# A change to a kernel

A Trainium2 kernel in raw Bass. Each change is traced through the code before it is run; then its result is given, and at the end why.

## The inputs

From the reference program:

~~~python
D_MODEL = 1024
BATCH = 1
SEQ = 256
DEPTH = 2
N_EVEN = (DEPTH + 1) // 2
N_ODD = DEPTH // 2
EPS = 1e-6
GRID_W = 64
MEM_LEN = 256
MEM_HEADS = 4
MEM_HEAD_DIM = 64
MEM_WIDTH = MEM_HEADS * MEM_HEAD_DIM
NA_HEADS = 12
NA_HEAD_DIM = 64
NA_WIDTH = NA_HEADS * NA_HEAD_DIM
NA_WIN_ROWS = 8
NA_WIN_COLS = 16
NA_QBLOCK = 16
NA_BAND = 32
GLA_HEADS = 4
GLA_DK = 96
GLA_DV = 192
GLA_KW = GLA_HEADS * GLA_DK
GLA_VW = GLA_HEADS * GLA_DV
GLA_GATE_RANK = 16
GLA_GATE_NORM = 16.0
GLA_CHUNK = 64
D_FF = 2816
N_EXPERTS = 8
TOP_K = 2
D_FF_EXPERT = 3584
MOE_BLOCK = 256
MIX_WIDTH = NA_WIDTH + MEM_WIDTH
EVEN_IN = 3 * NA_WIDTH + MEM_WIDTH
ODD_IN = 2 * GLA_KW + 2 * GLA_VW + 2 * GLA_GATE_RANK + MEM_WIDTH
kernel_name = "hybrid_natten_gla_moe_encoder"
_drawn_inputs = setup_inputs
def setup_inputs(seed: int = 0) -> dict:
    key = jax.random.key(seed)
    ks = iter(jax.random.split(key, 32))
    D = D_MODEL
    def nrm(shape, scale):
        return scale * jax.random.normal(next(ks), shape, jnp.float32)
    def gain(shape):
        return 1.0 + nrm(shape, 0.02)
    return {
        "x": nrm((BATCH, SEQ, D), 1.0),
        "mem": nrm((BATCH, MEM_LEN, D), 1.0),
        "even_norm1": gain((N_EVEN, D)),
        "even_w_in": nrm((N_EVEN, D, EVEN_IN), D ** -0.5),
        "even_rpb": nrm((N_EVEN, NA_HEADS, 2 * NA_WIN_ROWS - 1, 2 * NA_WIN_COLS - 1), 0.2),
        "even_w_out": nrm((N_EVEN, MIX_WIDTH, D), MIX_WIDTH ** -0.5),
        "even_norm2": gain((N_EVEN, D)),
        "even_w_gate": nrm((N_EVEN, D, D_FF), D ** -0.5),
        "even_w_up": nrm((N_EVEN, D, D_FF), D ** -0.5),
        "even_w_down": nrm((N_EVEN, D_FF, D), D_FF ** -0.5),
        "odd_norm1": gain((N_ODD, D)),
        "odd_w_in": nrm((N_ODD, D, ODD_IN), D ** -0.5),
        "odd_w_gk_fwd": nrm((N_ODD, GLA_GATE_RANK, GLA_KW), GLA_GATE_RANK ** -0.5),
        "odd_b_gk_fwd": nrm((N_ODD, GLA_KW), 0.1),
        "odd_w_gk_bwd": nrm((N_ODD, GLA_GATE_RANK, GLA_KW), GLA_GATE_RANK ** -0.5),
        "odd_b_gk_bwd": nrm((N_ODD, GLA_KW), 0.1),
        "odd_g_norm": gain((N_ODD, GLA_DV)),
        "odd_w_out": nrm((N_ODD, MIX_WIDTH, D), MIX_WIDTH ** -0.5),
        "odd_norm2": gain((N_ODD, D)),
        "odd_w_router": nrm((N_ODD, D, N_EXPERTS), D ** -0.5),
        "odd_w_gate": nrm((N_ODD, N_EXPERTS, D, D_FF_EXPERT), D ** -0.5),
        "odd_w_up": nrm((N_ODD, N_EXPERTS, D, D_FF_EXPERT), D ** -0.5),
        "odd_w_down": nrm((N_ODD, N_EXPERTS, D_FF_EXPERT, D), D_FF_EXPERT ** -0.5),
        "mem_norm": gain((D,)),
        "w_mem_kv": nrm((D, 2 * MEM_WIDTH), D ** -0.5),
        "final_norm": gain((D,)),
    }
def setup_inputs(seed=0):
    import zlib
    import numpy as np
    out = dict(_drawn_inputs(seed))
    spreads = {}
    factors = {'even_norm1': 2.964,
     'odd_b_gk_fwd': 17.678,
     'mem_norm': 8.0,
     'final_norm': 21.973,
     'even_norm2': 5.982,
     'odd_w_gk_fwd': 7.024,
     'odd_w_gk_bwd': 8.0,
     'odd_b_gk_bwd': 8.0,
     'odd_g_norm': 59.508,
     'odd_norm2': 8.0,
     'odd_norm1': 2.762}
    for name, (base, spread) in spreads.items():
        noise = np.random.default_rng([zlib.crc32(name.encode()), seed]).standard_normal(out[name].shape)
        drawn = base * np.exp(spread * noise) if base else spread * noise
        out[name] = __import__('jax').numpy.asarray(drawn.astype(out[name].dtype))
    for name, factor in factors.items():
        out[name] = (out[name] * factor).astype(out[name].dtype)
    return out
~~~

## The kernel

This version passes the check below. Parts that the changes do not touch are left out, as marked.

~~~python
from contextlib import ExitStack
import concourse.bass as bass
from concourse import mybir
ALU = mybir.AluOpType
ACT = mybir.ActivationFunctionType
F32 = mybir.dt.float32
F32R = mybir.dt.float32r
I32 = mybir.dt.int32
AX_X = mybir.AxisListType.X
P = 128
D = 1024
T = 256
TT = T // P
KD = D // P
EPS = 1e-6
HEAD = 64
NA_HEADS, MEM_HEADS = 12, 4
GRID_W = 64
ROWS = T // GRID_W
RPB_R, RPB_C = 15, 31
DR0 = 5
NDR = 6
GH, DK, DV = 4, 96, 192
KW, VW = GH * DK, GH * DV
CH = 64
NCH = T // CH
RANK = 16
D_FF = 2816
E = 8
FE = 3584
NEG = -1e30
RAW = 6
CUT = 3
SLOT = 2048
FF_W = 256
FF_N = D_FF // FF_W
FC = 512
NC = FE // FC
UNIT_SLOTS = 6 * NC
UNIT_LAND = 16 * UNIT_SLOTS // RAW
MAX_UNITS = E + 3
UCOLS = MAX_UNITS + 1
# ... lines 43 to 45 left out
S_FF = S_OUT0 + N_OUT
S_IN1 = S_FF + N_FF
S_OUT1 = S_IN1 + N_IN1
S_MOE = S_OUT1 + N_OUT
IN1_COLS = [(0, KW), (KW, KW)] + [(2 * KW + 384 * i, 384) for i in range(4)] + [(2 * KW + 2 * VW, 2 * RANK + 256)]
def slot_width(n):
    return 4 * IN1_COLS[(n - S_IN1) // 2][1] if S_IN1 <= n < S_OUT1 else SLOT
def ff_slot(kind, c):
    if kind == "down":
        return S_FF + (3 * (c + 1) + 1 if c + 1 < FF_N else 3 * FF_N - 1)
    return S_FF + (0 if c == 0 else 3 * c - 1) + (1 if kind == "up" else 0)
def mix_tile(item):
    return item // 2 if item < 16 else 6 + (item - 16) // 2
# ... lines 59 to 64 left out
    def put(name, a):
        full = np.zeros((P, a.shape[1]), np.float32)
        full[: a.shape[0]] = a
        col[name] = (sum(x.shape[1] for x in parts), a.shape[1])
        parts.append(full)
# ... lines 70 to 82 left out
def moe_slot(kind, c, half):
    if kind == "down":
        return (4 + 6 * c + 4 if c + 1 < NC else 4 + 6 * c) + half
    base = 0 if c == 0 else 4 + 6 * (c - 1)
    return base + (2 if kind == "up" else 0) + half
def build(nc, col, tables, x, mem, gains, rpb, gate_aug, g_norm, router, mem_kv, even_in, even_out,
          even_gate, even_up, even_down, odd_in, odd_out, exp_gate, exp_up, exp_down, out):
    with ExitStack() as ctx:
        def sb(name, shape, dt=F32):
            return ctx.enter_context(nc.sbuf_tensor(name, shape, dt))
        def sem(name):
            return ctx.enter_context(nc.semaphore(name))
        ps = ctx.enter_context(nc.psum_tensor("ps", [P, 8, 512], F32))
# ... lines 96 to 100 left out
        xt_hi = sb("xt_hi", [P, KD, T], F32R)
        xt_lo = sb("xt_lo", [P, KD, T], F32R)
# ... lines 103 to 112 left out
        stat = sb("stat", [P, 20, 2, 3])
        gnb = sb("gnb", [P, DV])
        rt_sb = sb("rt_sb", [P, KD, E])
        unit_i = sb("unit_i", [P, 4], I32)
        states = sb("states", [P, 2, 3, DV])
        ARENA = 13660
        arena = sb("arena", [P, ARENA])
        top = [0]
        def take(n):
            a = top[0]
            top[0] += n
            assert top[0] <= ARENA, top[0]
            return arena[:, a:a + n]
        def const(name, rows=P):
            a, n = col[name]
            return cst[0:rows, a:a + n]
        ident, iota = const("ident"), const("iota")
        qkT = take(14 * T).rearrange("p (i t) -> p i t", t=T)
        v0 = take(TT * 768).rearrange("p (t n) -> p t n", t=TT)
        bias = take(NA_HEADS * NDR * GRID_W).rearrange("p (x c) -> p x c", c=GRID_W)
        s_a = take(2 * 2 * T).rearrange("p (b t m) -> p b t m", b=2, t=2)
        pT_a = take(2 * 2 * T).rearrange("p (b j q) -> p b j q", b=2, j=2)
        rp_a = take(NA_HEADS * RPB_R).rearrange("p (h r) -> p h r", r=RPB_R)
        mem_sb = arena[:, 0:TT * D].rearrange("p (t d) -> p t d", t=TT)
# ... lines 137 to 152 left out
        gss = take(3 * 2 * GH).rearrange("p (x n) -> p x n", x=3)
        junk = arena[:, qe_at - 2 * DV:qe_at].rearrange("p (b n) -> p b n", b=2)
        top[0] = qe_at
        s_b = take(2 * 2 * T).rearrange("p (b t m) -> p b t m", b=2, t=2)
        pT_b = take(2 * 2 * T).rearrange("p (b j q) -> p b j q", b=2, j=2)
        top[0] = ke_at
        gk_w = take(2 * KW)
        zT = take(2 * T).rearrange("p (d t) -> p d t", d=2)
# ... lines 161 to 167 left out
        pick = take(TT * P).rearrange("p (t s) -> p t s", t=TT)
        pick_w = take(TT * P).rearrange("p (t s) -> p t s", t=TT)
        pick_wT = take(TT * P).rearrange("p (t s) -> p t s", t=TT)
        u_slot = take(TT * UCOLS).rearrange("p (t u) -> p t u", t=TT)
        u_wt = take(TT * UCOLS).rearrange("p (t u) -> p t u", t=TT)
        unit_f = take(4)
        r_at = top[0]
        gx_hi, gx_lo = xt_hi[:, :, 0:P], xt_lo[:, :, 0:P]
        top[0] = r_at
        def by_expert():
            return take(TT * E).rearrange("p (t e) -> p t e", t=TT)
# ... lines 179 to 184 left out
        def STATE_PS(d, k):
            bank, place = ((0, 0), (1, 0), (0, 1))[k] if d == 0 else ((1, 1), (2, 0), (5, 0))[k]
            return ps[0:DK, bank, DV * place:DV * (place + 1)]
        landed = [sem(f"landed_{r}") for r in range(RAW)]
        hi_ready, lo_ready, slot_done = sem("hi_ready"), sem("lo_ready"), sem("slot_done")
        tables_in, rpb_in, mem_in, x_in, gain_in = (
            sem("tables_in"), sem("rpb_in"), sem("mem_in"), sem("x_in"), sem("gain_in"))
        gnorm_in, router_in, gate_w_in, stored = (
            sem("gnorm_in"), sem("router_in"), sem("gate_w_in"), sem("stored"))
# ... lines 194 to 200 left out
        scores_done, scores_max, probs_exp, probs_ready, probs_turned, probsT_ready, heads_done = (
            sem("scores_done"), sem("scores_max"), sem("probs_exp"), sem("probs_ready"),
            sem("probs_turned"), sem("probsT_ready"), sem("heads_done"))
# ... lines 204 to 216 left out
            sem("state_done"), sem("states_ready"), sem("at_done"), sem("at_ready"), sem("o_done"),
            sem("o_copied"), sem("o_squared"), sem("o_ms"), sem("o_rstd"), sem("o_ready"))
        sgn_ready, o_turned = sem("sgn_ready"), sem("o_turned")
        dve_own = sem("dve_own")
        logits_done, gap_ready, gap_exp, masks_ready, ranks_done, units_ready = (
            sem("logits_done"), sem("gap_ready"), sem("gap_exp"), sem("masks_ready"),
            sem("ranks_done"), sem("units_ready"))
        silu_ready, hid_ready, hid_turned, hT_hi_ready, hT_lo_ready = (
            sem("silu_ready"), sem("hid_ready"), sem("hid_turned"), sem("hT_hi_ready"), sem("hT_lo_ready"))
        pick_ready, pick_turned, pickT_ready, gathered, gx_hi_ready, gx_lo_ready = (
            sem("pick_ready"), sem("pick_turned"), sem("pickT_ready"), sem("gathered"),
            sem("gx_hi_ready"), sem("gx_lo_ready"))
        y_ready_a, y_ready_v, scattered, h_added = (
            sem("y_ready_a"), sem("y_ready_v"), sem("scattered"), sem("h_added"))
        kp = "(k p) n -> p k n"
        block = ctx.enter_context(nc.Block())
        @block.sync
        def _(sp):
            def put(n, src):
                if n >= RAW:
                    sp.wait_ge(lo_ready, n - RAW + 1)
                k, width = src.shape[1], src.shape[2]
                sp.dma_start(raw[:, n % RAW, 0:k * width].rearrange("p (k n) -> p k n", k=k),
                             src).then_inc(landed[n % RAW], 16)
            def halves(n, w, c0, width):
                for half in range(2):
                    put(n + half, w.rearrange(kp, p=P)[:, 4 * half:4 * half + 4, c0:c0 + width])
            def next_gain(i):
                if i >= 1:
                    sp.wait_ge(xn_ready, 2 * i)
                sp.dma_start(gain[:], gains[i:i + 1, :].partition_broadcast(P)).then_inc(gain_in, 16)
            sp.dma_start(cst[:], tables).then_inc(tables_in, 16)
            sp.dma_start(rp_a[0:RPB_C], rpb).then_inc(rpb_in, 16)
            sp.dma_start(mem_sb, mem.rearrange("(t p) d -> p t d", p=P)).then_inc(mem_in, 16)
            next_gain(0)
            sp.dma_start(h[:], x.rearrange("(t p) d -> p t d", p=P)).then_inc(x_in, 16)
            halves(0, mem_kv, 0, 512)
            sp.dma_start(rt_sb[:], router.rearrange(kp, p=P)).then_inc(router_in, 16)
            sp.dma_start(gnb[:], g_norm.partition_broadcast(P)).then_inc(gnorm_in, 16)
            halves(S_IN0, even_in, 0, 512)
            next_gain(1)
# ... lines 258 to 308 left out
        def _(act):
            cut = [0]
            def high_to(last):
                while cut[0] <= last:
                    n = cut[0]
                    w = slot_width(n)
                    act.wait_ge(landed[n % RAW], 16 * (n // RAW + 1))
                    if n >= CUT:
                        act.wait_ge(slot_done, n - CUT + 1)
                    act.activation(w_hi[:, n % CUT, 0:w], raw[:, n % RAW, 0:w], ACT.Copy).then_inc(hi_ready, 1)
                    cut[0] += 1
            def products(n):
                high_to(n + CUT)
                act.wait_ge(slot_done, n + 1)
            def norm(i, src):
                if i >= 1:
                    act.wait_ge(turned, 4 * min(i, 5))
                for t in range(TT):
                    act.activation(xn[:, t, :], src[:, t, :], ACT.Square,
                                   accum_out=ss[:, 2 * i + t:2 * i + t + 1]).then_inc(sumsq_ready, 1)
            def turned_high(i):
                for b in range(4):
                    act.wait_ge(turned, 4 * i + b + 1)
                    act.activation(xt_hi[:, 2 * b:2 * b + 2, :],
                                   ps[:, b, :].rearrange("p (k t) -> p k t", k=2),
                                   ACT.Copy).then_inc(xt_hi_ready, 1)
            def attention(first, n, s, pT):
                for step in range(n + 2):
                    if step < n:
                        i = first + step
                        act.wait_ge(scores_max, i + 1)
                        for t in range(2):
                            act.activation(s[:, i % 2, t, :], s[:, i % 2, t, :], ACT.Exp,
                                           bias=stat[:, i, t, 0:1],
                                           accum_out=stat[:, i, t, 1:2]).then_inc(probs_exp, 1)
                    if 1 <= step <= n:
                        i = first + step - 1
                        act.wait_ge(probs_turned, i + 1)
                        if step >= 3:
                            act.wait_ge(heads_done, i - 1)
                        act.activation(pT[:, i % 2].rearrange("p j q -> p (j q)"), ps[:, 2 + i % 2, :],
                                       ACT.Copy).then_inc(probsT_ready, 1)
                    if step >= 2 and step % 2 == 1:
                        i = first + step - 2
                        act.wait_ge(heads_done, i + 1)
                        act.activation(xt_hi[:, mix_tile(i), :], ps[:, 4 + i // 2 % 2, 0:T],
                                       ACT.Copy).then_inc(mix_hi, 1)
# ... lines 356 to 463 left out
            def gather_high(v):
                for b in range(2):
                    act.wait_ge(gathered, v * 2 + (b + 1))
                    act.activation(gx_hi[:, 4 * b:4 * b + 4, :],
                                   ps[:, 2 + b, :].rearrange("p (k t) -> p k t", k=4),
                                   ACT.Copy).then_inc(gx_hi_ready, 1)
# ... lines 470 to 472 left out
            with act.Fori(0, n_more + E) as u:
                done = [CUT]
                def high_unit(last):
                    while done[0] <= last:
                        n = S_MOE + done[0]
                        act.wait_ge(landed[n % RAW], u * UNIT_LAND + 16 * (n // RAW + 1))
                        act.wait_ge(slot_done, u * UNIT_SLOTS + (n - CUT + 1))
                        act.activation(w_hi[:, n % CUT, :], raw[:, n % RAW, :], ACT.Copy).then_inc(hi_ready, 1)
                        done[0] += 1
                def unit_products(j):
                    high_unit(j + CUT)
                    act.wait_ge(slot_done, u * UNIT_SLOTS + (S_MOE + j + 1))
                def hT_high(i):
                    act.wait_ge(hid_turned, u * NC + (i + 1))
                    if i >= 2:
                        act.wait_ge(slot_done, u * UNIT_SLOTS + (S_MOE + moe_slot("down", i - 2, 1) + 1))
                    act.activation(hT_hi[:, i % 2, :], ps[:, 4, :], ACT.Copy).then_inc(hT_hi_ready, 1)
                for c in range(NC):
                    unit_products(moe_slot("gate", c, 1))
                    if c >= 2:
                        act.wait_ge(hid_ready, u * NC + (c - 1))
                    act.activation(silu_sb[:, c % 2, :], ps[:, 2 * (c % 2), :], ACT.Silu).then_inc(silu_ready, 1)
                    if c >= 1:
                        hT_high(c - 1)
                    if c == 4:
                        act.wait_ge(pick_turned, u + 1)
                        act.activation(pick_wT.rearrange("p t s -> p (t s)"), ps[:, 7, 0:2 * P],
                                       ACT.Copy).then_inc(pickT_ready, 1)
                high_unit(moe_slot("down", NC - 2, 1) + CUT)
                hT_high(NC - 1)
                gather_high(u + 1)
                unit_products(moe_slot("down", NC - 1, 1))
                act.activation(y_sb[:, 0:512], ps[:, 5, :], ACT.Copy).then_inc(y_ready_a, 1)
            act.wait_ge(h_added, (n_more + E) * 4)
            norm(5, h)
        @block.gpsimd
        def _(pool):
            nc.gpsimd.memset(mhalf[:], -0.5).then_inc(half_ready, 1)
            pool.wait_ge(half_ready, 1)
            def inverse_root(i):
                pool.wait_ge(ms_ready, i + 1)
                pool.tensor_tensor(rstd[:, 2 * i:2 * i + 2], ms[:, 2 * i:2 * i + 2], mhalf[:, 0:2],
                                   ALU.pow).then_inc(rstd_ready, 1)
            for i in range(4):
                inverse_root(i)
            pool.wait_ge(ff_added, 4)
            nc.gpsimd.memset(zT[0:32], 1.0).then_inc(zT_ones, 1)
            pool.wait_ge(turned, 16)
            nc.gpsimd.memset(at, 0.0).then_inc(at_zeroed, 1)
            pool.wait_ge(o_ms, 1)
            pool.tensor_tensor(gss[:, 2, :], gss[:, 1, :], mhalf[:], ALU.pow).then_inc(o_rstd, 1)
            for i in range(4, 6):
                inverse_root(i)
        @block.vector
        def _(dve):
            cut = [0]
            own = [0]
            def mark(ins):
                ins.then_inc(dve_own, 1)
                own[0] += 1
            def settle():
                dve.wait_ge(dve_own, own[0])
            def low_to(last):
                while cut[0] <= last:
                    n = cut[0]
                    w = slot_width(n)
                    dve.wait_ge(hi_ready, n + 1)
                    dve.tensor_tensor(w_lo[:, n % CUT, 0:w], raw[:, n % RAW, 0:w],
                                      w_hi[:, n % CUT, 0:w].bitcast(F32), ALU.subtract).then_inc(lo_ready, 1)
                    cut[0] += 1
            def products(n):
                low_to(n + CUT)
                dve.wait_ge(slot_done, n + 1)
            def norm(i, src):
                dve.wait_ge(sumsq_ready, 2 * i + 2)
                dve.tensor_scalar(ms[:, 2 * i:2 * i + 2], ss[:, 2 * i:2 * i + 2], 1.0 / D, EPS,
                                  ALU.mult, ALU.add).then_inc(ms_ready, 1)
                dve.wait_ge(gain_in, 16 * (i + 1))
                dve.wait_ge(rstd_ready, i + 1)
                for t in range(TT):
                    dve.scalar_tensor_tensor(xn[:, t, :], src[:, t, :], rstd[:, 2 * i + t:2 * i + t + 1], gain[:],
                                             ALU.mult, ALU.mult).then_inc(xn_ready, 1)
            def turned_low(i):
                for b in range(4):
                    dve.wait_ge(xt_hi_ready, 4 * i + b + 1)
                    dve.tensor_tensor(xt_lo[:, 2 * b:2 * b + 2, :],
                                      ps[:, b, :].rearrange("p (k t) -> p k t", k=2),
                                      xt_hi[:, 2 * b:2 * b + 2, :].bitcast(F32),
                                      ALU.subtract).then_inc(xt_lo_ready, 1)
            def attention(first, n, s, pairs0):
                pairs = pairs0
                for step in range(n + 2):
                    if step < n:
                        i = first + step
                        dve.wait_ge(scores_done, i + 1)
                        if step >= 2:
                            dve.wait_ge(probs_turned, i - 1)
                        for t in range(2):
                            src = ps[:, i % 2, T * t:T * (t + 1)]
                            if i < NA_HEADS:
                                x0 = i * NDR + 2 - 2 * t
                                mark(dve.scalar_tensor_tensor(
                                    s[:, i % 2, t, :], src, float(HEAD) ** -0.5,
                                    bias[:, x0:x0 + ROWS, :].rearrange("p x c -> p (x c)"), ALU.mult, ALU.add))
                            else:
                                mark(dve.tensor_scalar(s[:, i % 2, t, :], src, float(HEAD) ** -0.5, None, ALU.mult))
                        settle()
                        dve.tensor_reduce(stat[:, i, :, 0], s[:, i % 2], AX_X, ALU.max,
                                          negate=True).then_inc(scores_max, 1)
                    if 1 <= step <= n:
                        i = first + step - 1
                        dve.wait_ge(probs_exp, 2 * i + 2)
                        mark(dve.reciprocal(stat[:, i, :, 2], stat[:, i, :, 1]))
                        settle()
                        for t in range(2):
                            dve.tensor_scalar(s[:, i % 2, t, :], s[:, i % 2, t, :], stat[:, i, t, 2:3], None,
                                              ALU.mult).then_inc(probs_ready, 1)
                    if step >= 2 and step % 2 == 1:
                        i = first + step - 2
                        pairs += 1
                        dve.wait_ge(mix_hi, pairs)
                        dve.tensor_tensor(xt_lo[:, mix_tile(i), :], ps[:, 4 + i // 2 % 2, 0:T],
                                          xt_hi[:, mix_tile(i), :].bitcast(F32), ALU.subtract).then_inc(mix_lo, 1)
            def add_out(slot0):
                for c in range(2):
                    products(slot0 + 2 * c + 1)
                    for t in range(TT):
                        hs = h[:, t, 512 * c:512 * (c + 1)]
                        dve.tensor_tensor(hs, hs, ps[:, 4 + 2 * c + t, :], ALU.add).then_inc(out_added, 1)
# ... lines 602 to 608 left out
                    const("col_mask")[:, 7 * g:7 * g + n].unsqueeze(1).broadcast_to([P, 72, n]),
                    ALU.add).then_inc(bias_ready, 1)
            norm(0, mem_sb)
            turned_low(0)
            low_to(1)
            norm(1, h)
            products(1)
# ... lines 616 to 743 left out
            def over_t(a, n=E):
                return a.unsqueeze(1).broadcast_to([P, TT, n])
            def over_e(a):
                return a.unsqueeze(2).broadcast_to([P, TT, E])
            def first_of_largest(src, m, cand, idx, onehot):
                mark(dve.tensor_reduce(m, src, AX_X, ALU.max))
                settle()
                mark(dve.tensor_tensor(cand, src, over_e(m), ALU.is_equal))
                settle()
                mark(dve.scalar_tensor_tensor(cand, cand, -100.0, over_t(i8), ALU.mult, ALU.add))
                settle()
                mark(dve.tensor_reduce(idx, cand, AX_X, ALU.min))
                settle()
                mark(dve.tensor_tensor(onehot, cand, over_e(idx), ALU.is_equal))
                settle()
# ... lines 759 to 783 left out
                                          r_mask, ALU.add, ALU.mult))
            settle()
            mark(dve.tensor_scalar(u_slot[:, :, 0:E], r_cand, -1.0, None, ALU.add))
            mark(dve.tensor_scalar(r_over, ps[:, 1, TT * E:TT * E + E], float(P), None, ALU.is_gt))
            settle()
            mark(dve.tensor_tensor_scan(r_number, const("ones")[:, 0:E], r_over, 0.0, ALU.mult, ALU.add))
            settle()
# ... lines 791 to 803 left out
            mark(dve.tensor_copy(unit_f[:, 0:1], r_number[:, E - 1:E]))
            settle()
            dve.tensor_copy(unit_i[:], unit_f).then_inc(units_ready, 1)
            def build_picks(v):
                for t in range(TT):
                    place, wt = u_slot[:, t, bass.ds(v, 1)], u_wt[:, t, bass.ds(v, 1)]
                    dve.tensor_scalar(pick[:, t, :], iota, place, None, ALU.is_equal).then_inc(pick_ready, 1)
                    dve.tensor_scalar(pick_w[:, t, :], iota, place, wt, ALU.is_equal, ALU.mult
                                      ).then_inc(pick_ready, 1)
            def gather_low(v):
                for b in range(2):
                    dve.wait_ge(gx_hi_ready, v * 2 + (b + 1))
                    dve.tensor_tensor(gx_lo[:, 4 * b:4 * b + 4, :],
                                      ps[:, 2 + b, :].rearrange("p (k t) -> p k t", k=4),
                                      gx_hi[:, 4 * b:4 * b + 4, :].bitcast(F32), ALU.subtract
                                      ).then_inc(gx_lo_ready, 1)
            build_picks(0)
            gather_low(0)
            dve.wait_ge(units_ready, 1)
            n_more = dve.value_load(unit_i[0:1, 0:1], min_val=0, max_val=3)
            with dve.Fori(0, n_more + E) as u:
                done = [CUT]
                def low_unit(last):
                    while done[0] <= last:
                        n = S_MOE + done[0]
                        dve.wait_ge(hi_ready, u * UNIT_SLOTS + (n + 1))
                        dve.tensor_tensor(w_lo[:, n % CUT, :], raw[:, n % RAW, :],
                                          w_hi[:, n % CUT, :].bitcast(F32), ALU.subtract).then_inc(lo_ready, 1)
                        done[0] += 1
                def unit_products(j):
                    low_unit(j + CUT)
                    dve.wait_ge(slot_done, u * UNIT_SLOTS + (S_MOE + j + 1))
                def hT_low(i):
                    dve.wait_ge(hT_hi_ready, u * NC + (i + 1))
                    dve.tensor_tensor(hT_lo[:, i % 2, :], ps[:, 4, :], hT_hi[:, i % 2, :].bitcast(F32),
                                      ALU.subtract).then_inc(hT_lo_ready, 1)
                for c in range(NC):
                    if c >= 1:
                        low_unit(moe_slot("gate", c, 1) + CUT)
                        hT_low(c - 1)
                    unit_products(moe_slot("up", c, 1))
                    dve.wait_ge(silu_ready, u * NC + (c + 1))
                    dve.tensor_tensor(hid[:, c % 2, :], silu_sb[:, c % 2, :], ps[:, 2 * (c % 2) + 1, :],
                                      ALU.mult).then_inc(hid_ready, 1)
                    if c == 5:
                        dve.wait_ge(pick_turned, u + 1)
                        build_picks(u + 1)
                low_unit(moe_slot("down", NC - 2, 1) + CUT)
                hT_low(NC - 1)
                gather_low(u + 1)
                unit_products(moe_slot("down", NC - 1, 1))
                dve.tensor_copy(y_sb[:, 512:1024], ps[:, 6, :]).then_inc(y_ready_v, 1)
                for q in range(4):
                    hs = h[:, q // 2, 512 * (q % 2):512 * (q % 2) + 512]
                    dve.wait_ge(scattered, u * 4 + (q + 1))
                    dve.tensor_tensor(hs, hs, ps[:, q, :], ALU.add).then_inc(h_added, 1)
            norm(5, h)
        @block.tensor
        def _(pe):
            def mul3(dst, a, b, start, stop):
                pe.matmul(dst, a[0], b[0], start=start, stop=False)
                pe.matmul(dst, a[0], b[1], start=False, stop=False)
                return pe.matmul(dst, a[1], b[0], start=False, stop=stop)
            def slot(n, k):
                w = slot_width(n)
                return [a[:, n % CUT, 0:w].rearrange("p (k n) -> p k n", k=k) for a in (w_hi, w_lo)]
            def part(pair, *idx):
                return [a[(slice(None),) + idx] for a in pair]
            xt = (xt_hi, xt_lo)
            hT = (hT_hi, hT_lo)
            def turn(i):
                for t in range(TT):
                    pe.wait_ge(xn_ready, 2 * i + t + 1)
                    for k in range(KD):
                        o = T * (k % 2) + P * t
                        ins = pe.transpose(ps[:, k // 2, o:o + P], xn[:, t, P * k:P * (k + 1)], ident)
                        if t == 1 and k % 2 == 1:
                            ins.then_inc(turned, 1)
            def project(n0, groups, width):
                for half in range(2):
# ... lines 884 to 886 left out
                    for dst, form, tok, cols in groups:
                        for k4 in range(4):
# ... lines 889 to 893 left out
                            ins = mul3(dst, a, b, k == 0, k == KD - 1)
                    ins.then_inc(slot_done, 1)
            all_t = slice(0, T)
            tok = [slice(P * t, P * (t + 1)) for t in range(TT)]
            def attention(first, n, pT, q_of, k_of, v_of, pairs0):
                for step in range(n + 2):
                    if step < n:
                        i = first + step
                        r = slice(HEAD * (i % 2), HEAD * (i % 2) + HEAD)
                        if step >= 2:
                            pe.wait_ge(scores_max, i - 1)
                        for t in range(TT):
                            ins = pe.matmul(ps[:, i % 2, T * t:T * (t + 1)], q_of(i)[r, tok[t]], k_of(i)[r, :],
                                            start=True, stop=True)
                        ins.then_inc(scores_done, 1)
                    if 1 <= step <= n:
                        i = first + step - 1
                        pe.wait_ge(probs_ready, 2 * i + 2)
                        if step >= 3:
                            pe.wait_ge(probsT_ready, i - 1)
                        s = s_a if first == 0 else s_b
                        for t in range(TT):
                            for j in range(2):
                                o = T * j + P * t
                                ins = pe.transpose(ps[:, 2 + i % 2, o:o + P], s[:, i % 2, t, P * j:P * (j + 1)],
                                                   ident)
                        ins.then_inc(probs_turned, 1)
                    if step >= 2:
                        i = first + step - 2
                        r = slice(HEAD * (i % 2), HEAD * (i % 2) + HEAD)
                        pe.wait_ge(probsT_ready, i + 1)
                        if step >= 6 and i % 2 == 0:
                            pe.wait_ge(mix_lo, pairs0 + (i - first) // 2 - 1)
                        for j in range(2):
                            ins = pe.matmul(ps[r, 4 + i // 2 % 2, 0:T], v_of(i, j), pT[:, i % 2, j, :],
                                            start=(j == 0), stop=(j == 1))
                        ins.then_inc(heads_done, 1)
# ... lines 931 to 976 left out
            def project_out(slot0):
                for c in range(2):
                    project(slot0 + 2 * c, [(ps[:, 4 + 2 * c + t, :], "by token", tok[t], slice(0, 512))
                                            for t in range(TT)], 512)
# ... lines 981 to 1063 left out
            def state_products(i):
                for d in range(2):
                    for k in range(3):
                        n = k if d == 0 else 3 - k
                        r = slice(CH * (n % 2), CH * (n % 2) + CH)
                        ins = pe.matmul(STATE_PS(d, k), kdt[r, d, n // 2, DK * i:DK * (i + 1)],
                                        v1[r, n // 2, DV * i:DV * (i + 1)], start=True, stop=True)
                ins.then_inc(state_done, 1)
            def chunk_products(i):
                for t in range(TT):
                    for half in range(2):
                        o = T * i + P * t + CH * half
                        for d in range(2):
                            c0 = P * d + CH * t
                            ins = pe.matmul(ps[CH * half:CH * half + CH, 3 + i % 2, c0:c0 + CH],
                                            ke[0:DK, d, o:o + CH], qe[0:DK, d, o:o + CH], start=True, stop=True)
                ins.then_inc(at_done, 1)
# ... lines 1081 to 1116 left out
            project_out(S_OUT1)
            turn(4)
            pe.wait_ge(xt_lo_ready, 20)
            pe.wait_ge(router_in, 16)
            for t in range(TT):
                for k in range(KD):
                    for a in xt:
                        ins = pe.matmul(ps[:, 0, E * t:E * (t + 1)], a[:, k, tok[t]].bitcast(F32), rt_sb[:, k, :],
                                        start=(k == 0 and a is xt_hi), stop=(k == KD - 1 and a is xt_lo))
            ins.then_inc(logits_done, 1)
            pe.wait_ge(masks_ready, 1)
            before, ones = const("before"), const("ones")
# ... lines 1129 to 1133 left out
            def gather(v):
                pe.wait_ge(pick_ready, v * 4 + 4)
                for b in range(2):
                    for k in range(4 * b, 4 * b + 4):
                        for t in range(TT):
                            ins = pe.matmul(ps[:, 2 + b, P * (k % 4):P * (k % 4 + 1)], xn[:, t, P * k:P * (k + 1)],
                                            pick[:, t, :], start=(t == 0), stop=(t == 1))
                    ins.then_inc(gathered, 1)
# ... lines 1142 to 1145 left out
            with pe.Fori(0, n_more + E) as u:
                def cut_slot(j, k):
                    pe.wait_ge(lo_ready, u * UNIT_SLOTS + (S_MOE + j + 1))
                    return [a[:, (S_MOE + j) % CUT, :].rearrange("p (k n) -> p k n", k=k) for a in (w_hi, w_lo)]
                def hidden(kind, c):
                    for half in range(2):
                        w = cut_slot(moe_slot(kind, c, half), 4)
                        for k4 in range(4):
                            k = 4 * half + k4
                            ins = mul3(ps[:, 2 * (c % 2) + (kind == "up"), :], part(gx, k), part(w, k4),
                                       k == 0, k == KD - 1)
                        ins.then_inc(slot_done, 1)
                def turn_hidden(i):
                    pe.wait_ge(hid_ready, u * NC + (i + 1))
                    if i >= 1:
                        pe.wait_ge(hT_lo_ready, u * NC + i)
                    for j in range(4):
                        ins = pe.transpose(ps[:, 4, P * j:P * (j + 1)], hid[:, i % 2, P * j:P * (j + 1)], ident)
                    ins.then_inc(hid_turned, 1)
# ... lines 1165 to 1195 left out
                for q in range(4):
# ... lines 1197 to 1200 left out
                    if q == 2:
                        pe.wait_ge(gx_lo_ready, u * 2 + 4)
                    pe.matmul(ps[:, q, :], pick_wT[:, q // 2, :], y_sb[:, 512 * (q % 2):512 * (q % 2) + 512],
                              start=True, stop=True).then_inc(scattered, 1)
                pe.wait_ge(h_added, u * 4 + 4)
def kernel(**inputs):
    import numpy as np
    import concourse.bacc as bacc
    from concourse.bass_utils import run_bass_kernel_spmd as run
    a = {k: np.ascontiguousarray(v) for k, v in inputs.items()}
    tables, col = shape_constants(np)
    arrays = {
        "tables": tables,
        "x": a["x"][0],
        "mem": a["mem"][0],
        "gains": np.stack([a["mem_norm"], a["even_norm1"][0], a["even_norm2"][0], a["odd_norm1"][0],
                           a["odd_norm2"][0], a["final_norm"]]),
        "rpb": np.ascontiguousarray(np.transpose(a["even_rpb"][0], (2, 0, 1))),
        "gate_aug": np.concatenate([
            np.concatenate([a["odd_w_gk_fwd"][0], a["odd_w_gk_bwd"][0]], 1),
            np.concatenate([a["odd_b_gk_fwd"][0], a["odd_b_gk_bwd"][0]])[None, :]], 0),
        "g_norm": a["odd_g_norm"],
        "router": a["odd_w_router"][0],
        "mem_kv": a["w_mem_kv"],
        "even_in": a["even_w_in"][0],
        "even_out": a["even_w_out"][0],
        "even_gate": a["even_w_gate"][0],
        "even_up": a["even_w_up"][0],
        "even_down": a["even_w_down"][0],
        "odd_in": a["odd_w_in"][0],
        "odd_out": a["odd_w_out"][0],
        "exp_gate": a["odd_w_gate"][0],
        "exp_up": a["odd_w_up"][0],
        "exp_down": a["odd_w_down"][0],
    }
    nc = bacc.Bacc("TRN2", target_bir_lowering=False, num_devices=1)
    args = [nc.dram_tensor(n, v.shape, mybir.dt.from_np(v.dtype), kind="ExternalInput").ap()
            for n, v in arrays.items()]
    args.append(nc.dram_tensor("out", (T, D), F32, kind="ExternalOutput").ap())
    build(nc, col, *args)
    r = run(nc, [arrays], core_ids=[0])
    return r.results[0]["out"].reshape(1, T, D)
~~~

## The check

Each version is built for the chip and then run in the instruction-level simulator with its race detector on. The run must end, and the outputs must be finite and agree with the reference within bounds. A version can fail by a data race, a semaphore race, a deadlock, NaN or inf, wrong values, a read of memory that it has not written, or a refusal by the build. The simulator fills memory that was never written with NaN and refuses most reads of bytes that still belong to an earlier tile.

## Change 1, to the kernel above

~~~diff
--- before.py
+++ after.py
@@ -113,9 +113,11 @@
         stat = sb("stat", [P, 20, 2, 3])
         gnb = sb("gnb", [P, DV])
         rt_sb = sb("rt_sb", [P, KD, E])
+        rt_hi = sb("rt_hi", [P, KD, E], F32R)
+        rt_lo = sb("rt_lo", [P, KD, E], F32R)
         unit_i = sb("unit_i", [P, 4], I32)
         states = sb("states", [P, 2, 3, DV])
-        ARENA = 13660
+        ARENA = 13520
         arena = sb("arena", [P, ARENA])
         top = [0]
         def take(n):
@@ -130,7 +132,7 @@
         qkT = take(14 * T).rearrange("p (i t) -> p i t", t=T)
         v0 = take(TT * 768).rearrange("p (t n) -> p t n", t=TT)
         bias = take(NA_HEADS * NDR * GRID_W).rearrange("p (x c) -> p x c", c=GRID_W)
-        s_a = take(2 * 2 * T).rearrange("p (b t m) -> p b t m", b=2, t=2)
+        s_a = take(3 * 2 * T).rearrange("p (b t m) -> p b t m", b=3, t=2)
         pT_a = take(2 * 2 * T).rearrange("p (b j q) -> p b j q", b=2, j=2)
         rp_a = take(NA_HEADS * RPB_R).rearrange("p (h r) -> p h r", r=RPB_R)
         mem_sb = arena[:, 0:TT * D].rearrange("p (t d) -> p t d", t=TT)
@@ -153,8 +155,8 @@
         gss = take(3 * 2 * GH).rearrange("p (x n) -> p x n", x=3)
         junk = arena[:, qe_at - 2 * DV:qe_at].rearrange("p (b n) -> p b n", b=2)
         top[0] = qe_at
-        s_b = take(2 * 2 * T).rearrange("p (b t m) -> p b t m", b=2, t=2)
-        pT_b = take(2 * 2 * T).rearrange("p (b j q) -> p b j q", b=2, j=2)
+        s_b = take(3 * 2 * T).rearrange("p (b t m) -> p b t m", b=3, t=2)
+        pT_b = states[:].rearrange("p d k n -> p (d k n)")[:, 0:4 * T].rearrange("p (b j q) -> p b j q", b=2, j=2)
         top[0] = ke_at
         gk_w = take(2 * KW)
         zT = take(2 * T).rearrange("p (d t) -> p d t", d=2)
@@ -217,6 +219,7 @@
             sem("state_done"), sem("states_ready"), sem("at_done"), sem("at_ready"), sem("o_done"),
             sem("o_copied"), sem("o_squared"), sem("o_ms"), sem("o_rstd"), sem("o_ready"))
         sgn_ready, o_turned = sem("sgn_ready"), sem("o_turned")
+        rt_cut = sem("rt_cut")
         dve_own = sem("dve_own")
         logits_done, gap_ready, gap_exp, masks_ready, ranks_done, units_ready = (
             sem("logits_done"), sem("gap_ready"), sem("gap_exp"), sem("masks_ready"),
@@ -247,11 +250,11 @@
                 sp.dma_start(gain[:], gains[i:i + 1, :].partition_broadcast(P)).then_inc(gain_in, 16)
             sp.dma_start(cst[:], tables).then_inc(tables_in, 16)
             sp.dma_start(rp_a[0:RPB_C], rpb).then_inc(rpb_in, 16)
+            sp.dma_start(rt_sb[:], router.rearrange(kp, p=P)).then_inc(router_in, 16)
             sp.dma_start(mem_sb, mem.rearrange("(t p) d -> p t d", p=P)).then_inc(mem_in, 16)
             next_gain(0)
             sp.dma_start(h[:], x.rearrange("(t p) d -> p t d", p=P)).then_inc(x_in, 16)
             halves(0, mem_kv, 0, 512)
-            sp.dma_start(rt_sb[:], router.rearrange(kp, p=P)).then_inc(router_in, 16)
             sp.dma_start(gnb[:], g_norm.partition_broadcast(P)).then_inc(gnorm_in, 16)
             halves(S_IN0, even_in, 0, 512)
             next_gain(1)
@@ -333,23 +336,23 @@
                                    ps[:, b, :].rearrange("p (k t) -> p k t", k=2),
                                    ACT.Copy).then_inc(xt_hi_ready, 1)
             def attention(first, n, s, pT):
-                for step in range(n + 2):
+                for step in range(n + 3):
                     if step < n:
                         i = first + step
                         act.wait_ge(scores_max, i + 1)
                         for t in range(2):
-                            act.activation(s[:, i % 2, t, :], s[:, i % 2, t, :], ACT.Exp,
+                            act.activation(s[:, i % 3, t, :], s[:, i % 3, t, :], ACT.Exp,
                                            bias=stat[:, i, t, 0:1],
                                            accum_out=stat[:, i, t, 1:2]).then_inc(probs_exp, 1)
-                    if 1 <= step <= n:
-                        i = first + step - 1
+                    if 2 <= step < n + 2:
+                        i = first + step - 2
                         act.wait_ge(probs_turned, i + 1)
-                        if step >= 3:
+                        if step >= 4:
                             act.wait_ge(heads_done, i - 1)
                         act.activation(pT[:, i % 2].rearrange("p j q -> p (j q)"), ps[:, 2 + i % 2, :],
                                        ACT.Copy).then_inc(probsT_ready, 1)
-                    if step >= 2 and step % 2 == 1:
-                        i = first + step - 2
+                    if step >= 4 and step % 2 == 0:
+                        i = first + step - 3
                         act.wait_ge(heads_done, i + 1)
                         act.activation(xt_hi[:, mix_tile(i), :], ps[:, 4 + i // 2 % 2, 0:T],
                                        ACT.Copy).then_inc(mix_hi, 1)
@@ -498,11 +501,14 @@
                         act.wait_ge(pick_turned, u + 1)
                         act.activation(pick_wT.rearrange("p t s -> p (t s)"), ps[:, 7, 0:2 * P],
                                        ACT.Copy).then_inc(pickT_ready, 1)
+                high_unit(UNIT_SLOTS - 1)
+                hT_high(NC - 1)
                 high_unit(moe_slot("down", NC - 2, 1) + CUT)
-                hT_high(NC - 1)
                 gather_high(u + 1)
-                unit_products(moe_slot("down", NC - 1, 1))
+                high_unit(moe_slot("down", NC - 1, 0) + CUT)
+                act.wait_ge(slot_done, u * UNIT_SLOTS + (S_MOE + UNIT_SLOTS))
                 act.activation(y_sb[:, 0:512], ps[:, 5, :], ACT.Copy).then_inc(y_ready_a, 1)
+                high_unit(UNIT_SLOTS - 1 + CUT)
             act.wait_ge(h_added, (n_more + E) * 4)
             norm(5, h)
         @block.gpsimd
@@ -561,23 +567,23 @@
                                       ALU.subtract).then_inc(xt_lo_ready, 1)
             def attention(first, n, s, pairs0):
                 pairs = pairs0
-                for step in range(n + 2):
+                for step in range(n + 3):
                     if step < n:
                         i = first + step
                         dve.wait_ge(scores_done, i + 1)
-                        if step >= 2:
-                            dve.wait_ge(probs_turned, i - 1)
+                        if step >= 3:
+                            dve.wait_ge(probs_turned, i - 2)
                         for t in range(2):
                             src = ps[:, i % 2, T * t:T * (t + 1)]
                             if i < NA_HEADS:
                                 x0 = i * NDR + 2 - 2 * t
                                 mark(dve.scalar_tensor_tensor(
-                                    s[:, i % 2, t, :], src, float(HEAD) ** -0.5,
+                                    s[:, i % 3, t, :], src, float(HEAD) ** -0.5,
                                     bias[:, x0:x0 + ROWS, :].rearrange("p x c -> p (x c)"), ALU.mult, ALU.add))
                             else:
-                                mark(dve.tensor_scalar(s[:, i % 2, t, :], src, float(HEAD) ** -0.5, None, ALU.mult))
+                                mark(dve.tensor_scalar(s[:, i % 3, t, :], src, float(HEAD) ** -0.5, None, ALU.mult))
                         settle()
-                        dve.tensor_reduce(stat[:, i, :, 0], s[:, i % 2], AX_X, ALU.max,
+                        dve.tensor_reduce(stat[:, i, :, 0], s[:, i % 3], AX_X, ALU.max,
                                           negate=True).then_inc(scores_max, 1)
                     if 1 <= step <= n:
                         i = first + step - 1
@@ -585,10 +591,10 @@
                         mark(dve.reciprocal(stat[:, i, :, 2], stat[:, i, :, 1]))
                         settle()
                         for t in range(2):
-                            dve.tensor_scalar(s[:, i % 2, t, :], s[:, i % 2, t, :], stat[:, i, t, 2:3], None,
+                            dve.tensor_scalar(s[:, i % 3, t, :], s[:, i % 3, t, :], stat[:, i, t, 2:3], None,
                                               ALU.mult).then_inc(probs_ready, 1)
-                    if step >= 2 and step % 2 == 1:
-                        i = first + step - 2
+                    if step >= 4 and step % 2 == 0:
+                        i = first + step - 3
                         pairs += 1
                         dve.wait_ge(mix_hi, pairs)
                         dve.tensor_tensor(xt_lo[:, mix_tile(i), :], ps[:, 4 + i // 2 % 2, 0:T],
@@ -609,6 +615,10 @@
                     const("col_mask")[:, 7 * g:7 * g + n].unsqueeze(1).broadcast_to([P, 72, n]),
                     ALU.add).then_inc(bias_ready, 1)
             norm(0, mem_sb)
+            dve.wait_ge(router_in, 16)
+            dve.tensor_copy(rt_hi[:], rt_sb[:]).then_inc(rt_cut, 1)
+            dve.wait_ge(rt_cut, 1)
+            dve.tensor_tensor(rt_lo[:], rt_sb[:], rt_hi[:].bitcast(F32), ALU.subtract).then_inc(rt_cut, 1)
             turned_low(0)
             low_to(1)
             norm(1, h)
@@ -784,6 +794,21 @@
                                           r_mask, ALU.add, ALU.mult))
             settle()
             mark(dve.tensor_scalar(u_slot[:, :, 0:E], r_cand, -1.0, None, ALU.add))
+            def build_picks(v):
+                for t in range(TT):
+                    place, wt = u_slot[:, t, bass.ds(v, 1)], u_wt[:, t, bass.ds(v, 1)]
+                    dve.tensor_scalar(pick[:, t, :], iota, place, None, ALU.is_equal).then_inc(pick_ready, 1)
+                    dve.tensor_scalar(pick_w[:, t, :], iota, place, wt, ALU.is_equal, ALU.mult
+                                      ).then_inc(pick_ready, 1)
+            def gather_low(v):
+                for b in range(2):
+                    dve.wait_ge(gx_hi_ready, v * 2 + (b + 1))
+                    dve.tensor_tensor(gx_lo[:, 4 * b:4 * b + 4, :],
+                                      ps[:, 2 + b, :].rearrange("p (k t) -> p k t", k=4),
+                                      gx_hi[:, 4 * b:4 * b + 4, :].bitcast(F32), ALU.subtract
+                                      ).then_inc(gx_lo_ready, 1)
+            settle()
+            build_picks(0)
             mark(dve.tensor_scalar(r_over, ps[:, 1, TT * E:TT * E + E], float(P), None, ALU.is_gt))
             settle()
             mark(dve.tensor_tensor_scan(r_number, const("ones")[:, 0:E], r_over, 0.0, ALU.mult, ALU.add))
@@ -804,20 +829,6 @@
             mark(dve.tensor_copy(unit_f[:, 0:1], r_number[:, E - 1:E]))
             settle()
             dve.tensor_copy(unit_i[:], unit_f).then_inc(units_ready, 1)
-            def build_picks(v):
-                for t in range(TT):
-                    place, wt = u_slot[:, t, bass.ds(v, 1)], u_wt[:, t, bass.ds(v, 1)]
-                    dve.tensor_scalar(pick[:, t, :], iota, place, None, ALU.is_equal).then_inc(pick_ready, 1)
-                    dve.tensor_scalar(pick_w[:, t, :], iota, place, wt, ALU.is_equal, ALU.mult
-                                      ).then_inc(pick_ready, 1)
-            def gather_low(v):
-                for b in range(2):
-                    dve.wait_ge(gx_hi_ready, v * 2 + (b + 1))
-                    dve.tensor_tensor(gx_lo[:, 4 * b:4 * b + 4, :],
-                                      ps[:, 2 + b, :].rearrange("p (k t) -> p k t", k=4),
-                                      gx_hi[:, 4 * b:4 * b + 4, :].bitcast(F32), ALU.subtract
-                                      ).then_inc(gx_lo_ready, 1)
-            build_picks(0)
             gather_low(0)
             dve.wait_ge(units_ready, 1)
             n_more = dve.value_load(unit_i[0:1, 0:1], min_val=0, max_val=3)
@@ -848,15 +859,19 @@
                     if c == 5:
                         dve.wait_ge(pick_turned, u + 1)
                         build_picks(u + 1)
+                low_unit(UNIT_SLOTS - 1)
+                hT_low(NC - 1)
                 low_unit(moe_slot("down", NC - 2, 1) + CUT)
-                hT_low(NC - 1)
                 gather_low(u + 1)
-                unit_products(moe_slot("down", NC - 1, 1))
+                low_unit(moe_slot("down", NC - 1, 0) + CUT)
+                dve.wait_ge(slot_done, u * UNIT_SLOTS + (S_MOE + UNIT_SLOTS))
                 dve.tensor_copy(y_sb[:, 512:1024], ps[:, 6, :]).then_inc(y_ready_v, 1)
                 for q in range(4):
                     hs = h[:, q // 2, 512 * (q % 2):512 * (q % 2) + 512]
                     dve.wait_ge(scattered, u * 4 + (q + 1))
                     dve.tensor_tensor(hs, hs, ps[:, q, :], ALU.add).then_inc(h_added, 1)
+                    if q == 1:
+                        low_unit(UNIT_SLOTS - 1 + CUT)
             norm(5, h)
         @block.tensor
         def _(pe):
@@ -896,7 +911,7 @@
             all_t = slice(0, T)
             tok = [slice(P * t, P * (t + 1)) for t in range(TT)]
             def attention(first, n, pT, q_of, k_of, v_of, pairs0):
-                for step in range(n + 2):
+                for step in range(n + 3):
                     if step < n:
                         i = first + step
                         r = slice(HEAD * (i % 2), HEAD * (i % 2) + HEAD)
@@ -906,23 +921,23 @@
                             ins = pe.matmul(ps[:, i % 2, T * t:T * (t + 1)], q_of(i)[r, tok[t]], k_of(i)[r, :],
                                             start=True, stop=True)
                         ins.then_inc(scores_done, 1)
-                    if 1 <= step <= n:
-                        i = first + step - 1
+                    if 2 <= step < n + 2:
+                        i = first + step - 2
                         pe.wait_ge(probs_ready, 2 * i + 2)
-                        if step >= 3:
+                        if step >= 4:
                             pe.wait_ge(probsT_ready, i - 1)
                         s = s_a if first == 0 else s_b
                         for t in range(TT):
                             for j in range(2):
                                 o = T * j + P * t
-                                ins = pe.transpose(ps[:, 2 + i % 2, o:o + P], s[:, i % 2, t, P * j:P * (j + 1)],
+                                ins = pe.transpose(ps[:, 2 + i % 2, o:o + P], s[:, i % 3, t, P * j:P * (j + 1)],
                                                    ident)
                         ins.then_inc(probs_turned, 1)
-                    if step >= 2:
-                        i = first + step - 2
+                    if step >= 3:
+                        i = first + step - 3
                         r = slice(HEAD * (i % 2), HEAD * (i % 2) + HEAD)
                         pe.wait_ge(probsT_ready, i + 1)
-                        if step >= 6 and i % 2 == 0:
+                        if step >= 7 and i % 2 == 0:
                             pe.wait_ge(mix_lo, pairs0 + (i - first) // 2 - 1)
                         for j in range(2):
                             ins = pe.matmul(ps[r, 4 + i // 2 % 2, 0:T], v_of(i, j), pT[:, i % 2, j, :],
@@ -1117,12 +1132,11 @@
             project_out(S_OUT1)
             turn(4)
             pe.wait_ge(xt_lo_ready, 20)
-            pe.wait_ge(router_in, 16)
+            pe.wait_ge(rt_cut, 2)
             for t in range(TT):
                 for k in range(KD):
-                    for a in xt:
-                        ins = pe.matmul(ps[:, 0, E * t:E * (t + 1)], a[:, k, tok[t]].bitcast(F32), rt_sb[:, k, :],
-                                        start=(k == 0 and a is xt_hi), stop=(k == KD - 1 and a is xt_lo))
+                    ins = mul3(ps[:, 0, E * t:E * (t + 1)], part(xt, k, tok[t]), part((rt_hi, rt_lo), k),
+                               k == 0, k == KD - 1)
             ins.then_inc(logits_done, 1)
             pe.wait_ge(masks_ready, 1)
             before, ones = const("before"), const("ones")
@@ -1202,7 +1216,7 @@
                         pe.wait_ge(gx_lo_ready, u * 2 + 4)
                     pe.matmul(ps[:, q, :], pick_wT[:, q // 2, :], y_sb[:, 512 * (q % 2):512 * (q % 2) + 512],
                               start=True, stop=True).then_inc(scattered, 1)
-                pe.wait_ge(h_added, u * 4 + 4)
+                pe.wait_ge(h_added, u * 4 + 2)
 def kernel(**inputs):
     import numpy as np
     import concourse.bacc as bacc
~~~

### Trace

1. Hunks in order.
- New `rt_hi`, `rt_lo` [P,8,8] F32R; `ARENA` 13660 to 13520.
- `s_a` gets three slots; `s_b` gets three slots; `pT_b` moves onto `states`.
- New semaphore `rt_cut`; the router DMA is issued earlier.
- ACT, DVE and PE `attention` run n+3 steps with `s` indexed by i % 3, turning at lag 2, heads at lag 3, and mix on even steps.
- ACT and DVE tails of the expert loop cut weight slots in a different order; the last cut follows the y copy.
- DVE cuts the router after `norm(0, mem_sb)`; PE uses `mul3` for logits.
- `build_picks(0)` moves ahead of the overflow-unit arithmetic.
- PE ends a unit with `h_added` at 4u+2 instead of 4u+4.

2. Space. The two router tiles add 2·8·8·4 = 512 bytes per partition and the arena gives back 140·4 = 560, so the total falls by 48 bytes. First arena phase: 3584 + 1536 + 4608 + 1536 + 1024 + 180 = 12468 columns, below 13520. `s_b` now takes 1536 columns where `s_b` plus `pT_b` took 2048. The peaks of the other phases depend on partly missing `take` lines; the printed lines do not show whether one exceeds 13520. This stays as a residual risk.

3. `pT_b` on `states`. Needed 4·256 = 1024 columns; `states` has 2·3·192 = 1152, contiguous, F32, 128 partitions. ACT writes all 128 partitions before PE reads. Can the state products collide with it? If memory attention comes first, a copy into `states` of the products follows `state_done`, raised by a PE matmul later than the head matmuls; the Trainium skill (TensorE page) states that matmuls start and complete in program order. If it comes second, ACT writes `pT_b` after `probs_turned`, a later PE instruction than any PE read of `states`. The exact placement is left out, but both arrangements are ordered for PE reads.

4. Attention counts, first = 0. The mix mapping and `stat` size point to 16 items, then 4 with first = 16.
- Step 0: PE scores 0, DVE max 0, ACT exp 0. Step 1: DVE normalises item 0 after `probs_exp` 2.
- Step 2: PE waits `probs_ready` 2, turns item 0 into bank 2; ACT waits `probs_turned` 1 and copies.
- Step 3: DVE writes slot 3 % 3 = 0 after `probs_turned` ≥ 1, so item 0 is read. PE turns item 1, then heads 0 after `probsT_ready` 1.
- Step 4: DVE slot 1 needs `probs_turned` ≥ 2, items 0 and 1 turned. PE turns item 2 into bank 2 after `probsT_ready` ≥ 1. ACT writes `pT` slot 0 after `heads_done` ≥ 1, then mixes item 1 after `heads_done` 2.
- Step 7: PE heads 4 rewrites bank 4 after `mix_lo` ≥ 1, raised by DVE at step 4. Step 9: item 6 needs `mix_lo` ≥ 2, pair 1 in bank 5.
- Step 18 (n = 16): PE heads 15 ran at the same step; ACT mixes i = 15. Mix steps 4, 6, …, 18 give 8 pairs.
- n = 4, first = 16: slots 1, 2, 0, 1; step 3 needs `probs_turned` ≥ 17, which is item 16 turned. Mix at steps 4 and 6 for items 17 and 19.

5. Is there a cycle? At step 4 DVE's max and normalise come before its `mix_hi` wait. ACT's exp 4 needs that max, its mix needs PE heads 1, PE heads 1 needs `probsT_ready` 2 from ACT step 3, and PE's turn of item 2 needs `probs_ready` 6 from DVE step 3. Every edge points to an earlier item in its engine's order. Score banks 0/1 keep the `scores_max` guard, raised after `settle()` covers both PSUM reads.

6. Router. The DMA raises `router_in` to 16; DVE waits for it, copies to `rt_hi` (`rt_cut` 1), waits 1, subtracts (`rt_cut` 2). PE waits 2. Only DVE increments it, and the same-engine read after write has its wait. `part(xt, k, tok[t])` is [128,128] and `part((rt_hi, rt_lo), k)` is [128,8], all F32R, destination 8 fp32 columns of bank 0. `start` on t = 1 clears bits after t = 0 has finished. The missing lo·lo term is far below the logits' size; both halves are kept as `w_hi`/`w_lo` are. A routing flip would need a nearly exact tie.

7. `build_picks(0)`. It reads column 0 of `u_slot` and `u_wt`. `u_slot[:, :, 0:E]` is marked just above and `settle()` follows. Who writes `u_wt` column 0? That line is left out; it lies either before or after the new call, and the printed text does not say. Expert weights need only the logits and the one-hot masks, which precede the ranks, so an earlier write is natural. PE's `gather(0)` may now write banks 2 and 3 while DVE reads bank 1 for `r_over`; the banks differ. `gx_hi` lies in `xt_hi`, last read by the logits matmuls, which precede on PE.

8. Expert tail, NC = 7, 42 slots. Gate 6 is 34, 35; up 6 is 36, 37; down 5 is 38, 39; down 6 is 40, 41. ACT has cut up to 38 when c = 6 ends its gate. `high_unit(41)` needs slots 36, 37, 38 done. Slot 38 needs `hT` 5, already made by `hT_high(5)`, `hT_low(5)`. DVE cuts up to 40 before hid 6, and cut 40 needs only slot 37 done. Formerly ACT required slot 39 done before `hT_high(6)`; now only 38, a weaker demand. Then 42 after slot 39, 43 after slot 40, the y copy after all 42, and 44 after slot 41. DVE takes 41, hT, 42, gather, 43, y, and 44 after q = 1: same order as ACT, so no cross wait. Cuts per unit are 3..44, 42 in number, so `hi_ready` and `lo_ready` offsets hold. `w_lo` is overwritten only after `hi_ready`, itself after `slot_done` of slot n−3.

9. `pe.wait_ge(h_added, u * 4 + 2)`. Adds q = 2, 3 may still read banks 2 and 3 when PE enters the next unit. Gate 0 and up 0 write banks 0 and 1, whose adds are counted. Can PE reach bank 2 early? Gate 1 uses slots 4, 5 and bank 2. `cut_slot` for slot 3 already waits `lo_ready` of next-unit slot 3. DVE cut only up to 44, next-unit slot 2, inside this unit; slot 3 is cut in its next iteration, after add q = 3. The VectorE queue is strict FIFO, so the `lo_ready` raised by that later cut's completion stands behind both adds. The same chain puts the next unit's h adds after these, through `slot_done` and `scattered`. In the last unit, `norm(5, h)` on ACT still waits the full (n_more+E)·4.

10. Weighing. No printed line produces a race, cycle or bad value. The riskiest new access is gate 1's write of bank 2 after the weaker `h_added` wait; `pe.wait_ge(lo_ready, u * UNIT_SLOTS + (S_MOE + j + 1))` closes it through DVE order. Residual risks are the unseen arena peaks, the writer of `u_wt` and unseen uses of `states`. The forecast is that the version should pass.

Verdict before the run: it passes the check (chance of passing: 80 in 100).

### Result

The version passed the check.

## Why change 1 passed

A near version deadlocked:

~~~text
DeadlockException: Deadlock detected!
simulate(): machine quiescent with 31 timeline(s) still parked — deadlock:
  core 0 I-1976: parked on SemWait { wait: SyncWait { sync_type: semaphore, id: 191, ant_name: Some("hid_turned"), wait_mode: sem_ge_reg, wait_value: None, wait_reg: Some("Activation_tmp_1973") }, receive_overhead_ns: 4 }
  core 0 I-2055: parked on SemWait { wait: SyncWait { sync_type: semaphore, id: 122, ant_name: Some("ms_ready"), wait_mode: sem_ge_imm, wait_value: Some(6), wait_reg: None }, receive_overhead_ns: 35 }
[cut]
~~~

From that version to this one:

~~~diff
--- before.py
+++ after.py
@@ -502,4 +502,5 @@
                         act.activation(pick_wT.rearrange("p t s -> p (t s)"), ps[:, 7, 0:2 * P],
                                        ACT.Copy).then_inc(pickT_ready, 1)
+                high_unit(UNIT_SLOTS - 1)
                 hT_high(NC - 1)
                 high_unit(moe_slot("down", NC - 2, 1) + CUT)
@@ -859,4 +860,5 @@
                         dve.wait_ge(pick_turned, u + 1)
                         build_picks(u + 1)
+                low_unit(UNIT_SLOTS - 1)
                 hT_low(NC - 1)
                 low_unit(moe_slot("down", NC - 2, 1) + CUT)
~~~

The likeliest place to break was the end of an expert unit, where `hT_high(NC - 1)` on ACT waits for `hid_turned`.

- ACT's last `unit_products` is for gate slot 35, so it has cut slots up to 38.
- DVE must run `unit_products(moe_slot("up", 6, 1))`, that is `low_unit(40)`, before it writes hidden tile 6. Each cut there waits on `hi_ready`, for slots 39 and 40 too.
- PE's `turn_hidden(6)` waits for that `hid_ready`.

In the near version ACT went straight to `hT_high(NC - 1)`. The cycle is: ACT waits for `hid_turned`, PE, ahead of `turn_hidden(6)`, for `lo_ready` of slot 39, DVE for `hi_ready` of slot 39, and ACT never reaches that cut. The message fits: I-1976 is parked on `hid_turned` with an Activation register. The message gives no value; that it is tile 6 follows from the code, since the two added lines stand just before the tile 6 calls and change nothing earlier in the unit. I-2055, `ms_ready` at 6, is Pool's `inverse_root(5)`, a victim waiting for the final norm.

`high_unit(UNIT_SLOTS - 1)` before the wait cuts 39, 40 and 41. They need slots 36, 37 and 38 done, none of which needs hidden tile 6. The original kernel was protected by `high_unit(moe_slot("down", NC - 2, 1) + CUT)`, up to slot 42, before `hT_high(NC - 1)`. The rule, an engine must issue what its peers need before it blocks on them, comes from the code.

The trace in hindsight. Step 8 decided it, with the right counts (cut to 38, then 41), but it did not say why the cuts must precede `hT_high`.

False in step 8: "cut 40 needs only slot 37 done". `low_unit` waits on `hi_ready`, so DVE's cuts 39 and 40 also need ACT to have issued its own; that is the edge on which the near version hung. "same order as ACT, so no cross wait" compared the two tails, not the earlier `low_unit(40)`.

Steps 2, 3 and 7 rested partly on left-out lines: arena peaks, uses of `states`, the writer of `u_wt`. Step 4 inferred 16 items. The pass settles these for the simulator only; a chip was not run.

To carry over. When cuts that feed another engine are moved around a blocking wait, find the highest slot the peer must have before it can satisfy that wait, and check that the feeding engine has issued that slot's cut first.
